# A change to a kernel

A Trainium2 kernel in Tile for eight cores. Each change is traced through the code before it is run; then its result is given, and at the end why.

## The inputs

From the reference program:

~~~python
D_MODEL = 1024
BATCH = 1
SEQ = 1024
DEPTH = 1
HEAD_DIM = 64
A_HEADS = 8
A_WIDTH = A_HEADS * HEAD_DIM
B_HEADS = 8
B_WIDTH = B_HEADS * HEAD_DIM
B_KV = 2
B_HPG = B_HEADS // B_KV
KV_W = B_KV * HEAD_DIM
N_GATES = B_HEADS * 3
CHUNK = 128
L_CMP = 32
STRIDE_CMP = 16
CMP_HIDDEN = 256
L_SEL = 64
N_SEL = 16
WIN = 512
Q_BLOCK = 128
ROPE_THETA = 10000.0
N_GROUPS = 4
EXPERTS_PER_GROUP = 4
N_EXPERTS = N_GROUPS * EXPERTS_PER_GROUP
TOP_K_IN_GROUP = 2
D_FF_EXPERT = 512
D_PLE = 256
EPS = 1e-6
NEG = -1e30
FORCE = 1e6
OFF_Q = 2 * A_WIDTH
OFF_KV = OFF_Q + B_WIDTH
OFF_GATE = OFF_KV + 6 * KV_W
D_IN = OFF_GATE + N_GATES
kernel_name = 'hymba_gmlp_nsa_hiermoe_ple'
~~~

The reference program's inputs, by name, type and shape, before any split over the cores:

~~~text
x: bfloat16 [1, 1024, 1024]
p: bfloat16 [1, 1, 1024, 256]
norm_mix: bfloat16 [1, 1024]
w_in: bfloat16 [1, 1024, 2328]
gmlp_v_norm: bfloat16 [1, 512]
gmlp_w_s: bfloat16 [1, 8, 128, 128]
gmlp_b_s: bfloat16 [1, 8, 128]
cmp_pe_k: bfloat16 [1, 32, 64]
cmp_w1_k: bfloat16 [1, 2048, 256]
cmp_w2_k: bfloat16 [1, 256, 64]
cmp_pe_v: bfloat16 [1, 32, 64]
cmp_w1_v: bfloat16 [1, 2048, 256]
cmp_w2_v: bfloat16 [1, 256, 64]
out_norm_a: bfloat16 [1, 512]
out_norm_b: bfloat16 [1, 512]
w_o: bfloat16 [1, 1024, 1024]
norm_moe: bfloat16 [1, 1024]
router_group: bfloat16 [1, 1024, 4]
router_expert: bfloat16 [1, 1024, 16]
moe_w_gate: bfloat16 [1, 16, 1024, 512]
moe_w_up: bfloat16 [1, 16, 1024, 512]
moe_w_down: bfloat16 [1, 16, 512, 1024]
norm_ple: bfloat16 [1, 1024]
w_ple_proj: bfloat16 [1, 256, 1024]
w_ple_gate: bfloat16 [1, 1024, 1024]
norm_final: bfloat16 [1024]
~~~

## The kernel

This version passes the check below. Parts that the changes do not touch are left out, as marked.

~~~python
import contextlib
import numpy as np
import ml_dtypes
import concourse.bass as bass
from concourse import mybir
from concourse.libnrt import PhysicalAddress, get_dma_mask_from_physical, logical_to_physical_core_id
F32 = mybir.dt.float32
F16 = mybir.dt.float16
BF = mybir.dt.bfloat16
I32 = mybir.dt.int32
U32 = mybir.dt.uint32
ACT = mybir.ActivationFunctionType
ALU = mybir.AluOpType
AX = mybir.AxisListType
GROUPS = [list(range(8))]
EPS = 1e-6
NEGV = -1e30
NT = 11
def input_shard_spec():
    c8 = ("core_a", "core_b", "hbm")
    return {
        "x": (None, c8, None),
        "p": (None, None, c8, None),
        "moe_w_gate": (None, None, None, c8),
        "moe_w_up": (None, None, None, c8),
        "moe_w_down": (None, None, c8, None),
    }
def _consts():
    P = 128
    ident = np.eye(P, dtype=np.float32)
# ... lines 31 to 43 left out
    end = np.arange(128) * 16 + 31
# ... lines 45 to 52 left out
    def pack(d, dt):
        off, cols = {}, 0
        for n, a in d.items():
            off[n] = (cols, a.shape[1])
            cols += a.shape[1]
        return np.ascontiguousarray(np.concatenate(list(d.values()), 1).astype(dt)), off
    return csn, pack(f16, np.float16), pack(bf, ml_dtypes.bfloat16), pack(f32, np.float32)
def kernel(tc, ins, outs):
# ... lines 61 to 74 left out
    with es:
        sb = es.enter_context(tc.sbuf_pool(name="sb", bufs=1))
        wk = es.enter_context(tc.sbuf_pool(name="wk", bufs=2))
        ps = es.enter_context(tc.psum_pool(name="ps", bufs=1))
        dr = es.enter_context(tc.tile_pool(name="dr", bufs=1, space=bass.MemoryType.DRAM))
        def psA(dt=F32, shape=(128, 1024)):
            return ps.tile(list(shape), dt, tag="A", name="psA", bufs=2)
        def psT(dt=F16, shape=(128, 8, 128)):
            return ps.tile(list(shape), dt, tag="T", name="psT", bufs=2)
        def psO(dt=F32, shape=(128, 512)):
            return ps.tile(list(shape), dt, tag="O", name="psO", bufs=2)
        mh = sb.tile([128, 4], F32, name="mh")
        nc.gpsimd.memset(mh[:], -0.5)
        def rstd(dst, src):
            nc.vector.tensor_scalar_add(dst, src, EPS)
            nc.gpsimd.tensor_tensor(dst, dst, mh[:, 0:dst.shape[1]], ALU.pow)
        def ld(**kw):
            return tc.keep_in_program_order(nc.sync.dma_start(**kw))
        xb = sb.tile([128, 1024], BF, name="xb")
        K16 = sb.tile([128, c16.shape[1]], F16, name="K16")
        KB = sb.tile([128, cbf.shape[1]], BF, name="KB")
        K32 = sb.tile([128, c32.shape[1]], F32, name="K32")
        cst = sb.tile([128, 128], F16, name="cst")
        gmix = sb.tile([128, 8], BF, name="gmix")
        w_in = ins["w_in"][0].rearrange("(p k) c -> p k c", k=8)
        wkv = sb.tile([128, 8, 792], BF, name="wkv", tag="W1")
        wq = sb.tile([128, 8, 512], BF, name="wq", tag="X5")
        wuv = sb.tile([128, 2, 8, 512], BF, name="wuv", tag="W3")
        wu, wv = wuv[:, 0], wuv[:, 1]
        w1t = sb.tile([128, 2, 16, 256], BF, name="w1t", tag="W2")
        w1k, w1v = w1t[:, 0], w1t[:, 1]
        w1 = {"k": w1k, "v": w1v}
        def k32(n):
            o, w = o32[n]
            return K32[:, o:o + w]
        def k16(n):
            o, w = o16[n]
            return K16[:, o:o + w]
        def kb(n):
            o, w = obf[n]
            return KB[:, o:o + w]
        ld(out=xb[:], in_=ins["x"][0])
        idm = sb.tile([128, 384], BF, name="idm")
        identb, maskC, maskW = idm[:, 0:128], idm[:, 128:256], idm[:, 256:384]
        ld(out=idm[:], in_=dib[:, :])
        ld(out=K16[:], in_=d16[:, :])
        ld(out=gmix[:], in_=ins["norm_mix"][0].rearrange("(p k) -> p k", k=8))
        for h in range(2):
            ld(out=wq[:, 4 * h:4 * h + 4], in_=w_in[:, 4 * h:4 * h + 4, 1024:1536])
        ld(out=cst[:], in_=dcs[bass.ds(pid * 128, 128), :])
        for h in range(2):
            ld(out=wkv[:, 4 * h:4 * h + 4, 0:512], in_=w_in[:, 4 * h:4 * h + 4, 1536:2048])
        ld(out=wkv[:, :, 512:792], in_=w_in[:, :, 2048:2328])
        peT = sb.tile([128, 2, 128], BF, name="peT")
        nc.gpsimd.memset(peT[:], 0.0)
        ld(out=w1k, in_=ins["cmp_w1_k"][0].rearrange("(l p) h -> p l h", p=128))
        for a, kv in enumerate("kv"):
            ld(out=peT[0:16, a], in_=ins["cmp_pe_" + kv][0].rearrange("(l two) d -> l (two d)", two=2))
        w2 = sb.tile([128, 2, 2, 128], BF, name="w2")
        nc.gpsimd.memset(w2[:], 0.0)
        def gate(*aps):
            with tc.issue_after(cc.last_trigger.ins):
                for ap in aps:
                    nc.gpsimd.memset(ap, 0.0)
        wz = sb.tile([128, 512], BF, name="wz")
        nc.vector.memset(wz[:], 0.0)
        def warm(n, eng=nc.tensor):
            pz0 = psO()
            for r in range(n):
                eng.matmul(pz0[:], lhsT=wz[:, 0:128], rhs=wz[:], start=(r == 0), stop=(r == n - 1))
        warm(8)
        ssx = sb.tile([128, 1], F32, name="ssx")
        rsx = sb.tile([128, 2], F32, name="rsx")
        gm32 = sb.tile([128, 8], F32, name="gm32")
        nc.vector.tensor_copy(gm32[:], gmix[:])
        pt = psT(BF)
        for k in range(8):
            nc.tensor.transpose(pt[:, k], xb[:, k::8], identb)
        xT = sb.tile([128, 8, 128], F16, name="xT", tag="Y4")
        nc.vector.tensor_mul(xT[:], pt[:], gm32[:, :, None].to_broadcast([128, 8, 128]))
        junk = wk.tile([128, 1024], BF, name="junk", bufs=1)
# ... lines 156 to 158 left out
        cst2 = sb.tile([128, 128], F32, name="cst2")
        warm(8)
        def proj(out, w, lo, n):
            for k in range(8):
                nc.tensor.matmul(out, lhsT=xT[:, k], rhs=w[:, k, lo:lo + n], start=(k == 0), stop=(k == 7))
        def rope(out, z, H, tag, dup=False):
            t1 = wk.tile([128, H, 64], F16, name="t1" + tag, bufs=1)
            t2 = wk.tile([128, H, 64], F16, name="t2" + tag, bufs=1)
            nc.vector.tensor_mul(t1[:], z, cst2[:, None, 0:64].to_broadcast([128, H, 64]))
            nc.vector.tensor_mul(t2[:, :, 0:32], z[:, :, 32:64], cst2[:, None, 64:96].to_broadcast([128, H, 32]))
            nc.vector.tensor_mul(t2[:, :, 32:64], z[:, :, 0:32], cst2[:, None, 96:128].to_broadcast([128, H, 32]))
            if dup:
                nc.vector.tensor_add(out, t1[:, :, None, :].to_broadcast([128, H, 2, 64]),
                                     t2[:, :, None, :].to_broadcast([128, H, 2, 64]))
            else:
                nc.vector.tensor_add(out, t1[:], t2[:])
        kskw = sb.tile([128, 2, 2, 64], F16, name="kskw")
        kcvc = sb.tile([128, 2, 2, 64], F16, name="kcvc")
        vvS = sb.tile([128, 8, 131], F16, name="vvS")
        kkS = sb.tile([128, 8, 128], F16, name="kkS", tag="Y1")
        q2S = sb.tile([128, 8, 2, 128], F16, name="q2S", tag="X4")
        abS = sb.tile([128, 8, 64], F16, name="abS", tag="Q1")
        vv = sb.tile([128, 8, 131], F16, name="vv")
        kk = sb.tile([128, 8, 128], F16, name="kk", tag="Y2")
        q2 = sb.tile([128, 8, 2, 128], F16, name="q2", tag="X6")
        ab = sb.tile([128, 8, 64], F16, name="ab")
        ob = sb.tile([128, 8, 64], F16, name="ob")
        ohA = sb.tile([128, 9, 4], BF, name="ohA")
        nc.vector.memset(ohA[:, 8], 0.0)
        cbA = sb.tile([128, 8, 5], F32, name="cbA")
        WoA = sb.tile([128, 8, 2, 20], F32, name="WoA", tag="Z2")
        hnD = dr.tile([1024, 1024], BF, name="hnD")
        nc.gpsimd.memset(q2S[:], 0.0)
        c1 = contextlib.ExitStack()
        cc = c1.enter_context(tc.collective(replica_groups=GROUPS, sems=10, shared_outs=[
            kk[:], vv[:], q2[:], ab[:], ob[:], ohA[:], cbA[:], WoA[:], hnD[:]]))
        sems = list(cc.sems)
        def a2a(dst, src):
            sem = sems.pop()
            cc.remote_dma_broadcast_einops(dst, src, remote_sem=sem, rearrange="R p S f -> S p R f")
            cc.wait_inc(sem, 16, acquire=[dst])
        def allg(dst, src, out=None):
            sem = sems.pop()
            cc.remote_dma_broadcast_einops(dst, src, remote_sem=sem, repeat="R p f -> S p R f")
            cc.wait_inc(sem, 16, acquire=[dst if out is None else out])
        pq = psA()
        proj(pq[:, 0:512], wq, 0, 512)
# ... lines 206 to 208 left out
        with tc.high_priority():
            qd = sb.tile([128, 8, 2, 64], F16, name="qd", tag="Z1")
# ... lines 211 to 213 left out
                nc.tensor.transpose(ptq[:, h], qd[:, h].rearrange("p a d -> p (a d)"), k16("ident"))
# ... lines 215 to 217 left out
        def spread(z):
            return z.rearrange("p (g d) -> p g d", g=2)[:, :, None, :].to_broadcast([128, 2, 4, 64])
        def vslot(lo, hi):
            return vvS[:, :, lo:hi].rearrange("p (g r) d -> p g r d", g=2)
# ... lines 222 to 228 left out
                nc.tensor.transpose(pt[:, g], kskw[:, g].rearrange("p a d -> p (a d)"), k16("ident"))
# ... lines 230 to 237 left out
        ld(out=w1v, in_=ins["cmp_w1_v"][0].rearrange("(l p) h -> p l h", p=128))
        for a, kv in enumerate("kv"):
            ld(out=w2[:, a, :, 0:64], in_=ins["cmp_w2_" + kv][0].rearrange("(a p) d -> p a d", p=128))
        bsr = sb.tile([128, 128], BF, name="bsr")
        nc.gpsimd.memset(bsr[:], 0.0)
        gvb = sb.tile([128, 512], BF, name="gvb")
        wsr = sb.tile([128, 8, 128], BF, name="wsr", tag="Y5")
        gmoe = sb.tile([128, 8], BF, name="gmoe")
        rr = sb.tile([128, 8, 20], BF, name="rr")
        woh = sb.tile([128, 1024], BF, name="woh", tag="Z1")
        ld(out=KB[:], in_=dbf[:, :])
        ld(out=rr[:, :, 0:4], in_=ins["router_group"][0].rearrange("(k p) e -> p k e", p=128))
        ld(out=rr[:, :, 4:20], in_=ins["router_expert"][0].rearrange("(k p) e -> p k e", p=128))
        ld(out=gmoe[:], in_=ins["norm_moe"][0].rearrange("(k p) -> p k", p=128))
# ... lines 252 to 255 left out
        pc = psO(F32, (128, 2, 2, 64))
# ... lines 257 to 261 left out
        xs_ = sb.tile([128, 2, 8, 18], F16, name="xs_")
# ... lines 263 to 271 left out
        bc = sb.tile([128, 2, 2], F32, name="bc")
# ... lines 273 to 286 left out
        wor = sb.tile([128, 2, 4, 1024], BF, name="wor", tag="W5")
        wgu = sb.tile([128, 2, 16, 8, 64], BF, name="wgu")
        gate(wuv[0:1, 0, 0, 0:1], wuv[0:1, 1, 0, 0:1])
        ld(out=wv, in_=w_in[:, :, 512:1024])
        ld(out=wu, in_=w_in[:, :, 0:512])
        ld(out=gvb[:], in_=ins["gmlp_v_norm"][0:1, :].to_broadcast([128, 512]))
        ld(out=wsr[:], in_=ins["gmlp_w_s"][0].rearrange("h t s -> t h s"))
        E8 = sb.tile([128, 512], BF, name="E8")
        ld(out=E8[:], in_=de8[:, :])
        ld(out=bsr[0:8], in_=ins["gmlp_b_s"][0])
        gcat = sb.tile([128, 2, 4], BF, name="gcat")
        for a, nm in enumerate("ab"):
            ld(out=gcat[:, a], in_=ins["out_norm_" + nm][0].rearrange("(k p) -> p k", k=4))
            ld(out=wor[:, a], in_=ins["w_o"][0, 512 * a:512 * a + 512, :].rearrange("(k p) c -> p k c", k=4))
        ld(out=K32[:], in_=did[:, :])
        gmb = sb.tile([128, 1024], BF, name="gmb")
        ld(out=gmb[:], in_=ins["norm_moe"][0:1, :].to_broadcast([128, 1024]))
        for e in range(16):
            ld(out=wgu[:, 0, e], in_=ins["moe_w_gate"][0, e].rearrange("(p k) f -> p k f", k=8))
            ld(out=wgu[:, 1, e], in_=ins["moe_w_up"][0, e].rearrange("(p k) f -> p k f", k=8))
        gc32 = sb.tile([128, 2, 4], F32, name="gc32")
        gmo32 = sb.tile([128, 8], F32, name="gmo32")
        rr32 = sb.tile([128, 8, 20], F32, name="rr32")
        kcp = sb.tile([128, 128], F16, name="kcp")
        vcp = sb.tile([128, 64], F16, name="vcp")
        nc.gpsimd.memset(kcp[:], 0.0)
        nc.gpsimd.memset(vcp[:], 0.0)
        class Pinned:
            def __init__(self, eng):
                self.eng = eng
            def __getattr__(self, name):
                f = getattr(self.eng, name)
                return lambda *a, **k: tc.keep_in_program_order(f(*a, **k))
        te, ae, ve = nc.tensor, nc.scalar, nc.vector
        tp, vp, ap_ = Pinned(nc.tensor), Pinned(nc.vector), Pinned(nc.scalar)
        def compressed():
            abc = sb.tile([128, 8, 64], F16, name="abc")
            nc.vector.tensor_copy(abc[:].rearrange("p c (r s) -> p c r s", s=8), ab[:].rearrange("p r (c s) -> p c r s", s=8))
            hh_ = sb.tile([128, 2, 2, 63], F32, name="hh_")
# ... lines 326 to 328 left out
            gg = sb.tile([128, 2, 2, 128], F16, name="gg")
# ... lines 330 to 338 left out
        vug = sb.tile([128, 2, 512], F32, name="vug", tag="X2")
        vg, ug = vug[:, 0], vug[:, 1]
        ssv = sb.tile([128, 2], F32, name="ssv")
        oaT = sb.tile([128, 4, 128], F16, name="oaT")
        hA = sb.tile([128, 1024], F32, name="hA", tag="X4")
        wsT = sb.tile([128, 8, 128], BF, name="wsT")
        wsm = sb.tile([128, 8, 128], BF, name="wsm", tag="Y3")
        nc.gpsimd.tensor_mul(wsm[:], wsr[:], kb("tril")[:, None, :].to_broadcast([128, 8, 128]))
        def gm_uv():
            for w, g in ((wv, vg), (wu, ug)):
                pz = psT(F32, (128, 512))
                for k in range(8):
                    te.matmul(pz[:], lhsT=xT[:, k], rhs=w[:, k], start=(k == 0), stop=(k == 7))
                ae.activation(g, pz[:], ACT.Gelu_apprx_tanh, scale=rsx[:, 0:1])
        def gm_w():
            pw = psT(BF)
            for h in range(8):
                te.transpose(pw[:, h], wsm[:, h], identb)
            ae.copy(wsT[:], pw[:])
            jv = wk.tile([128, 1024], BF, name="junk", bufs=1)
            ae.activation(jv[:, 0:512], vg, ACT.Square, scale=512.0 ** -0.5, accum_out=ssv[:, 0:1])
            rstd(ssv[:, 0:1], ssv[:, 0:1])
            vn = sb.tile([128, 512], F16, name="vn")
            nc.gpsimd.tensor_mul(vn[:], vg, gvb[:])
            return vn
        def gm_mix(vn):
            vn2 = sb.tile([128, 512], F16, name="vn2", tag="Q3")
# ... lines 366 to 370 left out
            oa = sb.tile([128, 512], F32, name="oa")
            ve.tensor_mul(oa[:], pm[:], ug)
            jv = wk.tile([128, 1024], BF, name="junk", bufs=1)
            ae.activation(jv[:, 0:512], oa[:], ACT.Square, scale=512.0 ** -0.5, accum_out=ssv[:, 1:2])
            rstd(ssv[:, 1:2], ssv[:, 1:2])
            oan = sb.tile([128, 512], F16, name="oan", tag="Q3")
# ... lines 377 to 379 left out
        def gm_o(oan):
            pt = psT()
            for k in range(4):
                te.transpose(pt[:, k], oan[:, k * 128:(k + 1) * 128], k16("ident"))
            ve.tensor_mul(oaT[:], pt[:, 0:4], gc32[:, 0, :, None].to_broadcast([128, 4, 128]))
        def gm_p(half):
            sl = slice(half * 512, (half + 1) * 512)
            pH = psT(F32, (128, 512))
            for k in range(4):
                te.matmul(pH[:], lhsT=oaT[:, k], rhs=wor[:, 0, k, sl], start=(k == 0), stop=False)
            te.matmul(pH[:], lhsT=identb, rhs=xb[:, sl], start=False, stop=True)
            ae.copy(hA[:, sl], pH[:])
        W3 = sb.tile([128, 2, 4, 3, 20], BF, name="W3t", tag="Q1")
        R3 = sb.tile([128, 8, 3, 20], BF, name="R3")
        lA = sb.tile([128, 20], F32, name="lA")
        rem = sb.tile([128, 8, 20], F32, name="rem")
        def split3(dst, src, rem):
            for t in range(3):
                nc.gpsimd.tensor_copy(dst[:, :, t], src)
                if t < 2:
                    nc.gpsimd.tensor_sub(rem, src, dst[:, :, t])
                    src = rem
        def sum3(out, pL):
            nc.vector.reduce_sum(out, pL.rearrange("p (t e) -> p e t", t=3), axis=AX.X)
        def x_r():
            nc.gpsimd.tensor_copy(gmo32[:], gmoe[:])
            nc.gpsimd.tensor_mul(rr32[:], rr[:], gmo32[:, :, None].to_broadcast([128, 8, 20]))
            split3(R3[:], rr32[:], rem[:])
            pt = psT(BF)
            for k in range(8):
                te.transpose(pt[:, k], xb[:, k * 128:(k + 1) * 128], identb)
            xTb = sb.tile([128, 8, 128], BF, name="xTb", tag="Y1")
            ae.copy(xTb[:], pt[:])
            return xTb
        def x_l(xTb):
            pL = psT(F32, (128, 60))
            for k in range(8):
                te.matmul(pL[:], lhsT=xTb[:, k], rhs=R3[:, k].rearrange("p t e -> p (t e)"), start=(k == 0), stop=(k == 7))
            sum3(lA[:], pL[:])
        def wo_t():
            pt = psT(BF)
            for k in range(8):
                te.transpose(pt[:, k], woh[:, k * 128:(k + 1) * 128], identb)
            woT = sb.tile([128, 8, 192], BF, name="woT", tag="W1")
            nc.scalar.copy(woT[:, :, 0:128], pt[:])
            nc.gpsimd.tensor_copy(woT[:, :, 128:192], woT[:, :, 0:64])
            return woT
        def wo_r(woT):
            pw = psT(F32, (128, 2, 60))
            for half in range(2):
                for k in range(8):
                    te.matmul(pw[:, half], lhsT=woT[:, k, 64 * half:64 * half + 128], rhs=R3[:, k].rearrange("p t e -> p (t e)"),
                              start=(k == 0), stop=(k == 7))
            wow = sb.tile([128, 2, 20], F32, name="wow")
            for half in range(2):
                sum3(wow[:, half], pw[:, half])
            allg(WoA[:].rearrange("p r a e -> p r (a e)"), wow[:].rearrange("p a e -> p (a e)"))
        def wo_3():
            for a in range(2):
                for b in (0, 64):
                    split3(W3[b:b + 64, a], WoA[b:b + 64, b // 64::2, (b // 64 + a) % 2, :], rem[b:b + 64, 0:4])
        def oa_r():
            pL = psT(F32, (128, 60))
            for k in range(4):
                te.matmul(pL[:], lhsT=oaT[:, k], rhs=W3[:, 0, k].rearrange("p t e -> p (t e)"), start=(k == 0), stop=(k == 3))
            la2 = sb.tile([128, 20], F32, name="la2")
            sum3(la2[:], pL[:])
            nc.vector.tensor_add(lA[:], lA[:], la2[:])
        obS = sb.tile([128, 8, 64], F16, name="obS")
        st = {}
        def s_sel(i):
            S = psA()
            nm = wk.tile([128, 1], F32, name="nms")
# ... lines 453 to 462 left out
            P = wk.tile([128, 1024], F16, name="Psel", bufs=3)
            den = wk.tile([128, 3], F32, name="den", bufs=3)
# ... lines 465 to 467 left out
        def s_win(i):
            S = psA()
            nm = wk.tile([128, 2], F32, name="nmw")
# ... lines 471 to 493 left out
            P = wk.tile([128, 768], F16, name="Pwin")
# ... lines 495 to 498 left out
        def t_unit(kind, i):
            P, js, b, vo = st[(kind, i)]
            pt = psT()
            n = len(js)
            for a in range(n):
                te.transpose(pt[:, a], P[:, a * 128:(a + 1) * 128], k16("ident"))
            PT = wk.tile([128, 8, 128], F16, name="PT" + kind)
            if kind == "sel":
                ve.tensor_copy(PT[:, 0:n], pt[:, 0:n])
            else:
                ae.copy(PT[:, 0:n], pt[:, 0:n])
            st[("pt", kind, i)] = PT
        def v_unit(kind, i):
            P, js, b, vo = st[(kind, i)]
            PT = st[("pt", kind, i)]
# ... lines 514 to 522 left out
            if kind == "win":
                co = wk.tile([128, 3], F32, name="co")
# ... lines 525 to 527 left out
                w3 = wk.tile([128, 3, 64], F32, name="w3")
# ... lines 529 to 531 left out
        def su(kd, i):
            (s_sel if kd == "sel" else s_win)(i)
        A, B = "sel", "win"
# ... lines 535 to 561 left out
        wd = sb.tile([128, 8, 1024], BF, name="wd", tag="W2")
        ld(out=wd[0:64], in_=ins["moe_w_down"][0].rearrange("(pr two) f d -> two f pr d", two=2)[0])
        a2a(ob[:], obS[:])
        gate(wd[64:65, 0, 0:1])
        ld(out=wd[64:128], in_=ins["moe_w_down"][0].rearrange("(pr two) f d -> two f pr d", two=2)[1])
        warm(10)
        ssb = sb.tile([128, 1], F32, name="ssb")
        obv = ob[:].rearrange("p h d -> p (h d)")
        jb = wk.tile([128, 1024], BF, name="junk", bufs=1)
        h32 = sb.tile([128, 1024], F32, name="h32", tag="X6")
        hnb = sb.tile([128, 1024], BF, name="hnb", tag="Y3")
        ssh = sb.tile([128, 2], F32, name="ssh")
        rsh = sb.tile([128, 1], F32, name="rsh")
        lr = sb.tile([128, 20], F32, name="lr")
        with tc.high_priority():
# ... lines 577 to 579 left out
                nc.tensor.transpose(pt[:, k], obv[:, k * 128:(k + 1) * 128], k16("ident"))
            obT = sb.tile([128, 4, 128], F16, name="obT")
# ... lines 582 to 594 left out
            gm = sb.tile([128, 1], F32, name="gm")
            nc.vector.tensor_reduce(gm[:], lr[:, 0:4], AX.X, ALU.max)
            ge = sb.tile([128, 4], F32, name="ge")
            nc.vector.tensor_scalar(ge[:], lr[:, 0:4], gm[:], None, ALU.is_ge)
            gs = sb.tile([128, 4], F32, name="gs")
            nc.vector.tensor_tensor_scan(gs[:], k32("one")[:, 0:4], ge[:], 0.0, ALU.mult, ALU.add)
            oh = sb.tile([128, 4], BF, name="oh")
# ... lines 602 to 608 left out
        for half in range(2):
# ... lines 610 to 614 left out
        wpg = sb.tile([128, 8, 1024], BF, name="wpg", tag="W1")
        with tc.high_priority():
# ... lines 617 to 621 left out
            cmp = sb.tile([128, 4, 8], F32, name="cmp")
            nc.vector.tensor_tensor(cmp[:], pR[:, 8, :, None].to_broadcast([128, 4, 8]),
                                    k32("m128")[:, None, :].to_broadcast([128, 4, 8]), ALU.is_gt)
            nt = sb.tile([128, 5], F32, name="nt")
            nc.vector.memset(nt[:, 0:1], 0.0)
            nc.vector.reduce_sum(nt[:, 1:5], cmp[:], axis=AX.X)
            cs = sb.tile([128, 5], F32, name="cs")
            nc.vector.tensor_tensor_scan(cs[:], k32("one"), nt[:], 0.0, ALU.mult, ALU.add)
            sl4 = sb.tile([128, 8, 4], F32, name="sl4")
# ... lines 631 to 633 left out
            slot = sb.tile([128, 8], F32, name="slot")
            nc.vector.reduce_sum(slot[:], sl4[:], axis=AX.X)
            si = sb.tile([128, 8], I32, name="si")
            nc.vector.tensor_copy(si[:], slot[:])
            sp = sb.tile([128, 2, 8], I32, name="sp")
            nc.vector.tensor_single_scalar(sp[:, 0], si[:], 127, ALU.bitwise_and)
            nc.vector.tensor_single_scalar(sp[:, 1], si[:], 1920, ALU.bitwise_and)
            sf = sb.tile([128, 2, 8], F32, name="sf")
            lastd = nc.vector.tensor_copy(sf[:], sp[:])
            J = sb.tile([128, 8, NT], F16, name="J")
            nc.vector.tensor_tensor(J[:], k32("i128")[:, None, :].to_broadcast([128, 8, NT]),
                                    sf[:, 1, :, None].to_broadcast([128, 8, NT]), ALU.is_equal)
            Jt = sb.tile([128, 8, NT], F16, name="Jt")
            nc.vector.tensor_tensor(Jt[:], J[:], k32("tok1")[:, :, None].to_broadcast([128, 8, NT]), ALU.mult)
            Ap = sb.tile([128, 8, 128], F16, name="Ap")
# ... lines 649 to 653 left out
            idg = sb.tile([128, NT], U32, name="idg")
            nc.vector.tensor_scalar(idg[:], pI[:], 1.0, 0.0, ALU.subtract, ALU.max)
        lg = sb.tile([128, 20], F32, name="lg")
        with tc.issue_after(lastd.ins):
            nc.vector.tensor_scalar_mul(lg[:], lr[:], rsh[:])
        ngm = sb.tile([128, 1], F32, name="ngm")
        nc.vector.tensor_reduce(ngm[:], lg[:, 0:4], AX.X, ALU.max, negate=True)
        eg = sb.tile([128, 4], F32, name="eg")
        sg_ = sb.tile([128, 1], F32, name="sg_")
        nc.scalar.activation(eg[:], lg[:, 0:4], ACT.Exp, bias=ngm[:], accum_out=sg_[:])
        pen = sb.tile([128, 4], F32, name="pen")
        nc.vector.tensor_scalar(pen[:], oh[:], 1.0, 1e30, ALU.subtract, ALU.mult)
        lm = sb.tile([128, 4, 4], F32, name="lm")
        nc.vector.tensor_tensor(lm[:], lg[:, 4:20].rearrange("p (a b) -> p a b", a=4),
                                pen[:, :, None].to_broadcast([128, 4, 4]), ALU.add)
        m8 = sb.tile([128, 8], F32, name="m8")
        lmf = lm[:].rearrange("p a b -> p (a b)")
        nc.vector.max(m8[:], lmf)
        nm1 = sb.tile([128, 1], F32, name="nm1")
        nc.vector.tensor_scalar_mul(nm1[:], m8[:, 0:1], -1.0)
        ee = sb.tile([128, 16], F32, name="ee")
        nc.scalar.activation(ee[:], lmf, ACT.Exp, bias=nm1[:])
        cm = sb.tile([128, 16], F32, name="cm")
        s2 = sb.tile([128, 1], F32, name="s2")
        nc.vector.scalar_tensor_tensor(cm[:], lmf, m8[:, 1:2], ee[:], ALU.is_ge, ALU.mult, accum_out=s2[:])
        nc.vector.tensor_mul(s2[:], s2[:], sg_[:])
        nc.vector.reciprocal(s2[:], s2[:])
        c4 = sb.tile([128, 4], F32, name="c4")
        nc.vector.reduce_sum(c4[:], cm[:].rearrange("p (a b) -> p b a", a=4), axis=AX.X)
        cb = sb.tile([128, 5], F32, name="cb")
        nc.vector.tensor_scalar(cb[:, 0:4], c4[:], s2[:], rsh[:], ALU.mult, ALU.mult)
        nc.gpsimd.tensor_copy(cb[:, 4:5], rsh[:])
        sdum = sb.tile([128, 4], F32, name="sdum")
        nc.scalar.activation(sdum[:], cm[:, 0:4], ACT.Silu)
        allg(cbA[:], cb[:])
        c1.close()
        gcmp = sb.tile([128, NT, 3], F32, name="gcmp")
        nc.vector.tensor_tensor(gcmp[:], k32("iota11")[:, :, None].to_broadcast([128, NT, 3]),
                                cs[:, None, 1:4].to_broadcast([128, NT, 3]), ALU.is_ge)
        gj = sb.tile([128, NT], F32, name="gj")
        nc.vector.reduce_sum(gj[:], gcmp[:], axis=AX.X)
        gji = sb.tile([128, NT], I32, name="gji")
        nc.vector.tensor_copy(gji[:], gj[:])
        pad = sb.tile([128, NT], F32, name="pad")
        nc.vector.tensor_scalar(pad[:], pI[:], 0.5, 5000.0, ALU.is_lt, ALU.mult)
        ids = sb.tile([128, NT], U32, name="ids")
        nc.vector.scalar_tensor_tensor(ids[:], pI[:], 1.0, pad[:], ALU.subtract, ALU.add)
        Cp = sb.tile([128, 8, 5, NT], F16, name="Cp", tag="Z2")
        vp.tensor_tensor(Cp[:], J[:, :, None, :].to_broadcast([128, 8, 5, NT]),
                         cbA[:, :, :, None].to_broadcast([128, 8, 5, NT]), ALU.mult)
        cS = sb.tile([128, 5, NT], F32, name="cS")
        wpp = sb.tile([128, 2, 1024], BF, name="wpp", tag="X5")
        pown = sb.tile([128, 256], BF, name="pown")
        gpl = sb.tile([128, 8], BF, name="gpl", tag="Y2")
        gfb = sb.tile([128, 1024], BF, name="gfb", tag="Y5")
        wpgv = ins["w_ple_gate"][0].rearrange("(k p) c -> p k c", p=128)
        def after(ins_, *aps):
            with tc.issue_after(ins_):
                for ap in aps:
                    nc.gpsimd.memset(ap, 0.0)
        def prefetch(j, g):
            if j in (2, 3, 4, 5):
                k = 2 * (j - 2)
                after(g, wpg[0:1, k, 0:1])
                ld(out=wpg[:, k:k + 2], in_=wpgv[:, k:k + 2])
            elif j == 6:
                after(g, wpp[0:1, 0, 0:1], pown[0:1, 0:1], gpl[0:1, 0:1], gfb[0:1, 0:1])
                ld(out=wpp[:], in_=ins["w_ple_proj"][0].rearrange("(a p) c -> p a c", p=128))
                ld(out=pown[:], in_=ins["p"][0, 0])
                ld(out=gpl[:], in_=ins["norm_ple"][0].rearrange("(k p) -> p k", p=128))
                ld(out=gfb[:], in_=ins["norm_final"][None, :].to_broadcast([128, 1024]))
        yD = dr.tile([1024, 1024], BF, name="yD")
        tl = {}
        def m_in(j):
            xs = wk.tile([128, 1024], BF, name="xs", tag="Psel", bufs=3)
            g = nc.gpsimd.indirect_dma_start(out=xs[:], out_offset=None, in_=hnD[:],
                                             in_offset=bass.IndirectOffsetOnAxis(ap=idg[:, j:j + 1], axis=0))
            prefetch(j, g.ins)
            tl["xs", j] = xs
            return g.ins
        def m_t(j):
            xs = tl["xs", j]
            pt = psT(BF)
            for k in range(8):
                tp.transpose(pt[:, k], xs[:, k::8], identb)
            xg = wk.tile([128, 8, 128], BF, name="xg", tag="PTsel")
            (vp if j < 3 else nc.vector).tensor_copy(xg[:], pt[:])
            tl["xg", j] = xg
        def m_gr(j):
            with tc.issue_after(tl["last"].ins):
                tl["gr", j] = nc.tensor.value_load(gji[0:1, j:j + 1], min_val=0, max_val=3)
        def m_up(j):
            gr = tl["gr", j]
            xg = tl["xg", j]
            p1 = psO(F32, (128, 2, 4, 64))
            for k in range(8):
                m = tp.matmul(p1[:], lhsT=xg[:, k], rhs=wgu[:, :, bass.ds(gr * 4, 4), k, :], start=(k == 0), stop=(k == 7))
                if k == 3:
                    tl["last"] = m
                    if j + 1 < NT:
                        m_gr(j + 1)
            sg = wk.tile([128, 4, 64], F32, name="sg")
            nc.scalar.activation(sg[:], p1[:, 0], ACT.Silu, scale=cS[:, 4, j:j + 1])
            uc = wk.tile([128, 4, 64], F32, name="uc")
            nc.vector.tensor_mul(uc[:], p1[:, 1], cS[:, 0:4, j, None].to_broadcast([128, 4, 64]))
            hd = wk.tile([128, 4, 64], BF, name="hd")
            nc.vector.tensor_mul(hd[:], uc[:], sg[:])
            tl["hd", j] = hd
        def m_hT(j):
            pt = psT(BF, (128, 2, 128))
            hdf = tl["hd", j][:].rearrange("p a b -> p (a b)")
            for a in range(2):
                tp.transpose(pt[:, a], hdf[:, a * 128:(a + 1) * 128], identb)
            hd_T = wk.tile([128, 2, 128], BF, name="hd_T")
            nc.scalar.copy(hd_T[:], pt[:])
            tl["hT", j] = hd_T
        def m_down(j):
            gr, hd_T = tl["gr", j], tl["hT", j]
            ys = wk.tile([128, 1024], BF, name="ys", tag="PTwin")
            py = psA()
            for half in range(2):
                sl = slice(half * 512, (half + 1) * 512)
                for a in range(2):
                    tp.matmul(py[:, sl], lhsT=hd_T[:, a],
                                         rhs=wd[:, bass.ds(gr * 2 + a, 1), sl].rearrange("p a b -> p (a b)"),
                                         start=(a == 0), stop=(a == 1))
            nc.scalar.copy(ys[:], py[:])
            nc.gpsimd.indirect_dma_start(out=yD[:], out_offset=bass.IndirectOffsetOnAxis(ap=ids[:, j:j + 1], axis=0),
                                         in_=ys[:], in_offset=None, bounds_check=1023, oob_is_err=False)
        with tc.issue_after(m_in(0)):
            warm(10, tp)
        pC = psO(F32, (128, 5, NT))
        for r in range(8):
            tl["last"] = tp.matmul(pC[:], lhsT=Ap[:, r], rhs=Cp[:, r], start=(r == 0), stop=(r == 7))
        vp.tensor_copy(cS[:], pC[:])
        m_in(1)
        m_in(2)
# ... lines 791 to 794 left out
        fA = sb.tile([128, 4, 8, 256], BF, name="fA", tag="W5")
        for j in range(NT):
            if j + 3 < NT:
                with tc.issue_after(m_in(j + 3)):
                    nc.gpsimd.memset(fA[:, j // 2, 4 * (j % 2):4 * (j % 2) + 4].bitcast(F32), 0.0)
            if j + 2 < NT:
                m_t(j + 2)
            m_hT(j)
            if j + 1 < NT:
                m_up(j + 1)
            m_down(j)
        pq = psT(BF, (128, 2, 128))
        for a in range(2):
            nc.tensor.transpose(pq[:, a], pown[:, a * 128:(a + 1) * 128], identb)
        pTt = sb.tile([128, 2, 128], BF, name="pTt")
        nc.scalar.copy(pTt[:], pq[:])
        ppj = sb.tile([128, 1024], BF, name="ppj", tag="X4")
        for half in range(2):
            sl = slice(half * 512, (half + 1) * 512)
            pp = psO()
            for a in range(2):
                nc.tensor.matmul(pp[:], lhsT=pTt[:, a], rhs=wpp[:, a, sl], start=(a == 0), stop=(a == 1))
            nc.scalar.activation(ppj[:, sl], pp[:], ACT.Copy, scale=0.5)
        warm(26)
        yr = sb.tile([128, 4, 8, 256], BF, name="yr", tag="W3")
        with tc.collective(replica_groups=GROUPS, shared_outs=[yr[:], fA[:]], sems=8) as cc:
            for pc in range(4):
                cc.remote_dma_broadcast_einops(
                    yr[:, pc], yD[:, pc * 256:(pc + 1) * 256].rearrange("(s p) d -> p s d", p=128),
                    remote_sem=cc.sems[pc], rearrange="R p S f -> S p R f")
                cc.wait_inc(cc.sems[pc], 16, acquire=[yr[:, pc]])
            h2 = sb.tile([128, 1024], F32, name="h2", tag="X1")
            hbT = sb.tile([128, 8, 128], BF, name="hbT", tag="Y4")
            ss2 = sb.tile([128, 4], F32, name="ss2")
            rs2 = sb.tile([128, 1], F32, name="rs2")
            j2 = wk.tile([128, 1024], BF, name="junk", bufs=1)
            pgs = [psA(F32, (128, 512)) for _ in range(2)]
            def t_sum(pc):
                sl = slice(pc * 256, (pc + 1) * 256)
                py = psO(F32, (128, 256))
                for r in range(8):
                    tp.matmul(py[:], lhsT=identb, rhs=yr[:, pc, r], start=(r == 0), stop=(r == 7))
                vp.tensor_add(h2[:, sl], py[:], h32[:, sl])
                nc.scalar.activation(j2[:, sl], h2[:, sl], ACT.Square, scale=1.0 / 32.0, accum_out=ss2[:, pc:pc + 1])
            def t_tr(pc):
                pt = psT(F32, (128, 2, 128))
                for k in range(2):
                    tp.transpose(pt[:, k], h2[:, pc * 256 + k * 128:pc * 256 + (k + 1) * 128], k32("ident"))
                vp.tensor_mul(hbT[:, 2 * pc:2 * pc + 2], pt[:], gpl[:, 2 * pc:2 * pc + 2, None].to_broadcast([128, 2, 128]))
            def t_gate(pc):
                for oh_ in range(2):
                    for k in range(2 * pc, 2 * pc + 2):
                        tp.matmul(pgs[oh_][:], lhsT=hbT[:, k], rhs=wpg[:, k, oh_ * 512:(oh_ + 1) * 512], start=(k == 0), stop=(k == 7))
            for pc in range(6):
                if pc < 4:
                    t_sum(pc)
                if 1 <= pc < 5:
                    t_tr(pc - 1)
                if pc >= 2:
                    t_gate(pc - 2)
            nc.vector.reduce_sum(rs2[:], ss2[:], axis=AX.X)
            nc.vector.tensor_scalar(rs2[:], rs2[:], EPS, 4.0, ALU.add, ALU.mult)
            nc.gpsimd.tensor_tensor(rs2[:], rs2[:], mh[:, 0:1], ALU.pow)
            gt = sb.tile([128, 1024], BF, name="gt", tag="Y3")
            hg = sb.tile([128, 1024], F32, name="hg", tag="X6")
            ss3 = sb.tile([128, 2], F32, name="ss3")
            rs3 = sb.tile([128, 1], F32, name="rs3")
            for half in range(2):
                sl = slice(half * 512, (half + 1) * 512)
                nc.scalar.activation(gt[:, sl], pgs[half][:], ACT.Tanh, scale=rs2[:])
                vp.scalar_tensor_tensor(gt[:, sl], gt[:, sl], 1.0, ppj[:, sl], ALU.add, ALU.mult)
                vp.tensor_add(h2[:, sl], h2[:, sl], gt[:, sl])
                nc.scalar.activation(j2[:, sl], h2[:, sl], ACT.Square, scale=1.0 / 32.0, accum_out=ss3[:, half:half + 1])
                (nc.gpsimd, nc.vector)[half].tensor_mul(hg[:, sl], h2[:, sl], gfb[:, sl])
            nc.vector.tensor_scalar(rs3[:], ss3[:, 0:1], ss3[:, 1:2], EPS, ALU.add, ALU.add)
            nc.gpsimd.tensor_tensor(rs3[:], rs3[:], mh[:, 0:1], ALU.pow)
            fo = sb.tile([128, 1024], BF, name="fo", tag="Y1")
            for pc in range(4):
# ... lines 873 to 877 left out
            for arm in tc.SwitchCoreId([mybir.EngineType.Pool], n=512):
                me = arm.logical % 8
                phys = [logical_to_physical_core_id(arm.logical - me + r, arm.node_id_4) for r in range(8)]
                home = PhysicalAddress.from_phys(phys[0], node_id=arm.node_id_4)
                masks = [get_dma_mask_from_physical(c, home.phys) for c in phys]
                for pc in range(4):
                    cc.remote_dma(fA[:, pc, me], fo[:, pc * 256:(pc + 1) * 256], remote_sem=cc.sems[4 + pc],
                                  pid=home.pnc, routing_id=home.rid, dma_engine_mask=masks[me])
                    if me == 0:
                        cc.wait_inc(cc.sems[4 + pc], sum(bin(m).count("1") for m in masks), acquire=[fA[:, pc]])
        for pc in range(4):
            nc.sync.dma_start(out=outs[0][0].rearrange("(n p) d -> p n d", p=128)[:, :, pc * 256:(pc + 1) * 256],
                              in_=fA[:, pc])
~~~

## The check

Each version is built for the chip and then run in the instruction-level simulator with its race detector on. The run must end, and the outputs must be finite and agree with the reference within bounds. A version can fail by a data race, a semaphore race, a deadlock, NaN or inf, wrong values, a read of memory that it has not written, or a refusal by the build. The simulator fills memory that was never written with NaN and refuses most reads of bytes that still belong to an earlier tile. Tile gives a tile its slot at its first write; tiles of one tag take their slots in the order in which the code first writes them, while other ready work may be reordered; a deadlock over slots is found when the kernel is built.

## Change 1, to the kernel above

~~~diff
--- before.py
+++ after.py
@@ -285,7 +285,7 @@
                     ph[:, :, :, 8 * g:8 * g + 8].rearrange("p b h s -> p (b h) s")[:, None].to_broadcast([128, 4, 4, 8]))
         a2a(ab[:], abS[:])
         wor = sb.tile([128, 2, 4, 1024], BF, name="wor", tag="W5")
-        wgu = sb.tile([128, 2, 16, 8, 64], BF, name="wgu")
+        wgu = sb.tile([128, 2, 8, 8, 2, 64], BF, name="wgu")
         gate(wuv[0:1, 0, 0, 0:1], wuv[0:1, 1, 0, 0:1])
         ld(out=wv, in_=w_in[:, :, 512:1024])
         ld(out=wu, in_=w_in[:, :, 0:512])
@@ -302,8 +302,8 @@
         gmb = sb.tile([128, 1024], BF, name="gmb")
         ld(out=gmb[:], in_=ins["norm_moe"][0:1, :].to_broadcast([128, 1024]))
         for e in range(16):
-            ld(out=wgu[:, 0, e], in_=ins["moe_w_gate"][0, e].rearrange("(p k) f -> p k f", k=8))
-            ld(out=wgu[:, 1, e], in_=ins["moe_w_up"][0, e].rearrange("(p k) f -> p k f", k=8))
+            ld(out=wgu[:, 0, e // 2, :, e % 2], in_=ins["moe_w_gate"][0, e].rearrange("(p k) f -> p k f", k=8))
+            ld(out=wgu[:, 1, e // 2, :, e % 2], in_=ins["moe_w_up"][0, e].rearrange("(p k) f -> p k f", k=8))
         gc32 = sb.tile([128, 2, 4], F32, name="gc32")
         gmo32 = sb.tile([128, 8], F32, name="gmo32")
         rr32 = sb.tile([128, 8, 20], F32, name="rr32")
@@ -681,7 +681,7 @@
         c4 = sb.tile([128, 4], F32, name="c4")
         nc.vector.reduce_sum(c4[:], cm[:].rearrange("p (a b) -> p b a", a=4), axis=AX.X)
         cb = sb.tile([128, 5], F32, name="cb")
-        nc.vector.tensor_scalar(cb[:, 0:4], c4[:], s2[:], rsh[:], ALU.mult, ALU.mult)
+        nc.vector.tensor_scalar_mul(cb[:, 0:4], c4[:], s2[:])
         nc.gpsimd.tensor_copy(cb[:, 4:5], rsh[:])
         sdum = sb.tile([128, 4], F32, name="sdum")
         nc.scalar.activation(sdum[:], cm[:, 0:4], ACT.Silu)
@@ -694,6 +694,17 @@
         nc.vector.reduce_sum(gj[:], gcmp[:], axis=AX.X)
         gji = sb.tile([128, NT], I32, name="gji")
         nc.vector.tensor_copy(gji[:], gj[:])
+        ge4 = sb.tile([128, 4], F32, name="ge4")
+        nc.vector.scalar_tensor_tensor(ge4[:], cs[:, 0:4], 128.0, pR[:, 8], ALU.mult, ALU.add)
+        nj4 = sb.tile([128, NT, 4], F32, name="nj4")
+        nc.vector.tensor_tensor(nj4[:], ge4[:, None, :].to_broadcast([128, NT, 4]),
+                                k32("i128")[:, :, None].to_broadcast([128, NT, 4]), ALU.subtract)
+        nc.vector.tensor_scalar(nj4[:], nj4[:], 0.0, 128.0, ALU.max, ALU.min)
+        nc.vector.tensor_mul(nj4[:, :, 1:4], nj4[:, :, 1:4], gcmp[:])
+        nj = sb.tile([128, NT], F32, name="nj")
+        nc.vector.reduce_sum(nj[:], nj4[:], axis=AX.X)
+        nji = sb.tile([128, NT], I32, name="nji")
+        nc.vector.tensor_scalar(nji[:], nj[:], 16.0, None, ALU.max)
         pad = sb.tile([128, NT], F32, name="pad")
         nc.vector.tensor_scalar(pad[:], pI[:], 0.5, 5000.0, ALU.is_lt, ALU.mult)
         ids = sb.tile([128, NT], U32, name="ids")
@@ -733,6 +744,7 @@
             return g.ins
         def m_t(j):
             xs = tl["xs", j]
+            (vp if j < 3 else nc.vector).tensor_scalar_mul(xs[:], xs[:], cS[:, 4, j:j + 1])
             pt = psT(BF)
             for k in range(8):
                 tp.transpose(pt[:, k], xs[:, k::8], identb)
@@ -742,31 +754,38 @@
         def m_gr(j):
             with tc.issue_after(tl["last"].ins):
                 tl["gr", j] = nc.tensor.value_load(gji[0:1, j:j + 1], min_val=0, max_val=3)
+                n = nc.tensor.value_load(nji[0:1, j:j + 1], min_val=16, max_val=128)
+                tl["sr", j] = nc.tensor.shape_register(j % 4)
+                nc.tensor.move_shape([tl["sr", j]], [[(1, n)]])
         def m_up(j):
-            gr = tl["gr", j]
+            gr, sr = tl["gr", j], tl["sr", j]
             xg = tl["xg", j]
-            p1 = psO(F32, (128, 2, 4, 64))
-            for k in range(8):
-                m = tp.matmul(p1[:], lhsT=xg[:, k], rhs=wgu[:, :, bass.ds(gr * 4, 4), k, :], start=(k == 0), stop=(k == 7))
-                if k == 3:
+            cbr = wk.tile([128, 4, 64], F16, name="cbr", bufs=1)
+            nc.vector.tensor_copy(cbr[:], cS[:, 0:4, j, None].to_broadcast([128, 4, 64]))
+            cbT = psT(F32, (128, 2, 128))
+            p1 = psO(F32, (128, 4, 128))
+            for b in range(4):
+                for k in range(8):
+                    w = wgu[:, b // 2, bass.ds(gr * 2 + b % 2, 1), k].rearrange("p a b f -> p (a b f)")
+                    if k == 0:
+                        m = tp.matmul(p1[:, b], lhsT=w, rhs=xg[:, k], start=True, stop=False)
+                    else:
+                        m = tp.matmul(p1[:, b].shape_from_register(sr), lhsT=w, rhs=xg[:, k].shape_from_register(sr),
+                                      start=False, stop=(k == 7))
+                if b == 1:
                     tl["last"] = m
                     if j + 1 < NT:
                         m_gr(j + 1)
-            sg = wk.tile([128, 4, 64], F32, name="sg")
-            nc.scalar.activation(sg[:], p1[:, 0], ACT.Silu, scale=cS[:, 4, j:j + 1])
-            uc = wk.tile([128, 4, 64], F32, name="uc")
-            nc.vector.tensor_mul(uc[:], p1[:, 1], cS[:, 0:4, j, None].to_broadcast([128, 4, 64]))
-            hd = wk.tile([128, 4, 64], BF, name="hd")
-            nc.vector.tensor_mul(hd[:], uc[:], sg[:])
-            tl["hd", j] = hd
-        def m_hT(j):
-            pt = psT(BF, (128, 2, 128))
-            hdf = tl["hd", j][:].rearrange("p a b -> p (a b)")
-            for a in range(2):
-                tp.transpose(pt[:, a], hdf[:, a * 128:(a + 1) * 128], identb)
-            hd_T = wk.tile([128, 2, 128], BF, name="hd_T")
-            nc.scalar.copy(hd_T[:], pt[:])
-            tl["hT", j] = hd_T
+                    for a in range(2):
+                        tp.matmul(cbT[:, a], lhsT=cbr[:, 2 * a:2 * a + 2].rearrange("p a f -> p (a f)"), rhs=k16("ident"),
+                                  start=True, stop=True)
+            sg = wk.tile([128, 2, 128], F32, name="sg")
+            nc.scalar.activation(sg[:], p1[:, 0:2], ACT.Silu)
+            uc = wk.tile([128, 2, 128], F32, name="uc")
+            nc.vector.tensor_mul(uc[:], sg[:], cbT[:])
+            hd = wk.tile([128, 2, 128], BF, name="hd")
+            nc.vector.tensor_mul(hd[:], uc[:], p1[:, 2:4])
+            tl["hT", j] = hd
         def m_down(j):
             gr, hd_T = tl["gr", j], tl["hT", j]
             ys = wk.tile([128, 1024], BF, name="ys", tag="PTwin")
@@ -799,7 +818,6 @@
                     nc.gpsimd.memset(fA[:, j // 2, 4 * (j % 2):4 * (j % 2) + 4].bitcast(F32), 0.0)
             if j + 2 < NT:
                 m_t(j + 2)
-            m_hT(j)
             if j + 1 < NT:
                 m_up(j + 1)
             m_down(j)
@@ -815,46 +833,67 @@
             for a in range(2):
                 nc.tensor.matmul(pp[:], lhsT=pTt[:, a], rhs=wpp[:, a, sl], start=(a == 0), stop=(a == 1))
             nc.scalar.activation(ppj[:, sl], pp[:], ACT.Copy, scale=0.5)
-        warm(26)
-        yr = sb.tile([128, 4, 8, 256], BF, name="yr", tag="W3")
-        with tc.collective(replica_groups=GROUPS, shared_outs=[yr[:], fA[:]], sems=8) as cc:
-            for pc in range(4):
+        warm(15)
+        yr = sb.tile([128, 8192], BF, name="yr", tag="W3")
+        CB = [(0, 128), (128, 256), (384, 256), (640, 256), (896, 128)]
+        NC = len(CB)
+        yrv = [yr[:, 8 * o:8 * (o + w)].rearrange("p (r f) -> p r f", r=8) for o, w in CB]
+        with tc.collective(replica_groups=GROUPS, shared_outs=[yr[:], fA[:]], sems=NC + 4) as cc:
+            for pc, (o, w) in enumerate(CB):
                 cc.remote_dma_broadcast_einops(
-                    yr[:, pc], yD[:, pc * 256:(pc + 1) * 256].rearrange("(s p) d -> p s d", p=128),
+                    yrv[pc], yD[:, o:o + w].rearrange("(s p) d -> p s d", p=128),
                     remote_sem=cc.sems[pc], rearrange="R p S f -> S p R f")
-                cc.wait_inc(cc.sems[pc], 16, acquire=[yr[:, pc]])
+                cc.wait_inc(cc.sems[pc], 16, acquire=[yrv[pc]])
+            sent = cc.last_trigger.ins
             h2 = sb.tile([128, 1024], F32, name="h2", tag="X1")
+            hp = sb.tile([128, 1024], F32, name="hp", tag="X2")
             hbT = sb.tile([128, 8, 128], BF, name="hbT", tag="Y4")
-            ss2 = sb.tile([128, 4], F32, name="ss2")
+            ss2 = sb.tile([128, NC], F32, name="ss2")
             rs2 = sb.tile([128, 1], F32, name="rs2")
             j2 = wk.tile([128, 1024], BF, name="junk", bufs=1)
             pgs = [psA(F32, (128, 512)) for _ in range(2)]
             def t_sum(pc):
-                sl = slice(pc * 256, (pc + 1) * 256)
-                py = psO(F32, (128, 256))
-                for r in range(8):
-                    tp.matmul(py[:], lhsT=identb, rhs=yr[:, pc, r], start=(r == 0), stop=(r == 7))
+                o, w = CB[pc]
+                sl = slice(o, o + w)
+                vp.tensor_add(yrv[pc][:, 4:6], yrv[pc][:, 4:6], yrv[pc][:, 6:8])
+                py = psO(F32, (128, w))
+                for r in range(6):
+                    tp.matmul(py[:], lhsT=identb, rhs=yrv[pc][:, r], start=(r == 0), stop=(r == 5))
                 vp.tensor_add(h2[:, sl], py[:], h32[:, sl])
                 nc.scalar.activation(j2[:, sl], h2[:, sl], ACT.Square, scale=1.0 / 32.0, accum_out=ss2[:, pc:pc + 1])
+                if pc < NC - 1:
+                    with tc.issue_after(sent):
+                        nc.gpsimd.tensor_add(hp[:, sl], h2[:, sl], ppj[:, sl])
             def t_tr(pc):
-                pt = psT(F32, (128, 2, 128))
-                for k in range(2):
-                    tp.transpose(pt[:, k], h2[:, pc * 256 + k * 128:pc * 256 + (k + 1) * 128], k32("ident"))
-                vp.tensor_mul(hbT[:, 2 * pc:2 * pc + 2], pt[:], gpl[:, 2 * pc:2 * pc + 2, None].to_broadcast([128, 2, 128]))
-            def t_gate(pc):
-                for oh_ in range(2):
-                    for k in range(2 * pc, 2 * pc + 2):
-                        tp.matmul(pgs[oh_][:], lhsT=hbT[:, k], rhs=wpg[:, k, oh_ * 512:(oh_ + 1) * 512], start=(k == 0), stop=(k == 7))
-            for pc in range(6):
-                if pc < 4:
-                    t_sum(pc)
-                if 1 <= pc < 5:
+                o, w = CB[pc]
+                n, k0 = w // 128, o // 128
+                pt = psT(F32, (128, n, 128))
+                for k in range(n):
+                    tp.transpose(pt[:, k], h2[:, o + k * 128:o + (k + 1) * 128], k32("ident"))
+                vp.tensor_mul(hbT[:, k0:k0 + n], pt[:], gpl[:, k0:k0 + n, None].to_broadcast([128, n, 128]))
+            def t_gate(k0, k1, half):
+                for k in range(k0, k1):
+                    tp.matmul(pgs[half][:], lhsT=hbT[:, k], rhs=wpg[:, k, half * 512:(half + 1) * 512], start=(k == 0), stop=(k == 7))
+            for pc in range(NC):
+                t_sum(pc)
+                if pc == 0:
+                    warm(4, tp)
+                if pc >= 1:
                     t_tr(pc - 1)
-                if pc >= 2:
-                    t_gate(pc - 2)
+                if 2 <= pc < NC - 1:
+                    o, w = CB[pc - 2]
+                    for half in range(2):
+                        t_gate(o // 128, (o + w) // 128, half)
+            k2 = CB[NC - 3][0] // 128
+            t_gate(k2, 7, 0)
+            t_tr(NC - 1)
+            t_gate(k2, 5, 1)
+            t_gate(7, 8, 0)
+            t_gate(5, 8, 1)
             nc.vector.reduce_sum(rs2[:], ss2[:], axis=AX.X)
             nc.vector.tensor_scalar(rs2[:], rs2[:], EPS, 4.0, ALU.add, ALU.mult)
             nc.gpsimd.tensor_tensor(rs2[:], rs2[:], mh[:, 0:1], ALU.pow)
+            nc.gpsimd.tensor_add(hp[:, CB[-1][0]:], h2[:, CB[-1][0]:], ppj[:, CB[-1][0]:])
             gt = sb.tile([128, 1024], BF, name="gt", tag="Y3")
             hg = sb.tile([128, 1024], F32, name="hg", tag="X6")
             ss3 = sb.tile([128, 2], F32, name="ss3")
@@ -862,8 +901,8 @@
             for half in range(2):
                 sl = slice(half * 512, (half + 1) * 512)
                 nc.scalar.activation(gt[:, sl], pgs[half][:], ACT.Tanh, scale=rs2[:])
-                vp.scalar_tensor_tensor(gt[:, sl], gt[:, sl], 1.0, ppj[:, sl], ALU.add, ALU.mult)
-                vp.tensor_add(h2[:, sl], h2[:, sl], gt[:, sl])
+                vp.tensor_mul(gt[:, sl], gt[:, sl], ppj[:, sl])
+                vp.tensor_add(h2[:, sl], hp[:, sl], gt[:, sl])
                 nc.scalar.activation(j2[:, sl], h2[:, sl], ACT.Square, scale=1.0 / 32.0, accum_out=ss3[:, half:half + 1])
                 (nc.gpsimd, nc.vector)[half].tensor_mul(hg[:, sl], h2[:, sl], gfb[:, sl])
             nc.vector.tensor_scalar(rs3[:], ss3[:, 0:1], ss3[:, 1:2], EPS, ALU.add, ALU.add)
@@ -881,10 +920,10 @@
                 home = PhysicalAddress.from_phys(phys[0], node_id=arm.node_id_4)
                 masks = [get_dma_mask_from_physical(c, home.phys) for c in phys]
                 for pc in range(4):
-                    cc.remote_dma(fA[:, pc, me], fo[:, pc * 256:(pc + 1) * 256], remote_sem=cc.sems[4 + pc],
+                    cc.remote_dma(fA[:, pc, me], fo[:, pc * 256:(pc + 1) * 256], remote_sem=cc.sems[NC + pc],
                                   pid=home.pnc, routing_id=home.rid, dma_engine_mask=masks[me])
                     if me == 0:
-                        cc.wait_inc(cc.sems[4 + pc], sum(bin(m).count("1") for m in masks), acquire=[fA[:, pc]])
+                        cc.wait_inc(cc.sems[NC + pc], sum(bin(m).count("1") for m in masks), acquire=[fA[:, pc]])
         for pc in range(4):
             nc.sync.dma_start(out=outs[0][0].rearrange("(n p) d -> p n d", p=128)[:, :, pc * 256:(pc + 1) * 256],
                               in_=fA[:, pc])
~~~

### Trace

1. The diff, in order.
   - `wgu` becomes `[128, 2, 8, 8, 2, 64]`; its 32 loads are re-indexed.
   - `cb[:, 0:4]` loses its `rsh` factor.
   - New `ge4`, `nj4`, `nj`, `nji` read `cs`, `pR[:, 8]`, `i128`, `gcmp`.
   - `m_t` scales `xs` in place by `cS[:, 4, j]`.
   - `m_gr` loads a count and sets shape register `j % 4`.
   - `m_up` computes transposed outputs in `p1` (tag O), adds `cbr` and `cbT` (tag T), and fills `hT`. `m_hT` goes.
   - In the tail, `yr` is flat with five chunks and 9 semaphores. `hp` is new on tag X2. `t_sum` adds two source pairs in place, and the gate order changes.
   - Output semaphores move to `NC + pc`.

2. Weight layout. Expert 0 goes to pair 0, parity 0; expert 7 to pair 3, parity 1; expert 15 to pair 7, parity 1. The element count is unchanged: 2·16·8·64 = 2·8·8·2·64. With `gr=3`, `b=3`, the read is `wgu[:, 1, ds(7, 1), k]`, flattened to 128 columns (parity, f), which are the up weights of experts 14 and 15. The maximum index is 7 of 8. Output partitions are therefore (parity, f). `wd` holds parity 0 on partitions 0–63 and parity 1 on 64–127, with `pr = gr*2+a`. `hd_T[:, a]` as stationary contracts over exactly those rows.

3. Are the counts right? `cs` is the scan of `nt` with a leading zero, so `cs[g]` is the first tile of group g. The older `cmp` compares `pR[:, 8]` with multiples of 128, so it holds group totals. `J` compares `slot & 1920` with `i128`, so `i128[j] = 128j`. Take totals 300, 0, 500, 224: `cs = 0,3,3,7`, ends 300, 384, 884, 1120.
   - Tile 0: group 0 gives 128; groups 1–3 are masked by `gcmp`. Sum 128.
   - Tile 2: 300−256 = 44.
   - Tile 3: group 0 clamps to 0, group 1 gives 384−384 = 0, group 2 gives 128.
   - Tile 6: 884−768 = 116.
   - Tile 8: group 3 gives 96.
   - Tile 10: 0, raised to 16.
   
   All values lie within the declared 16 to 128. The STT reads one PSUM input, `pR`, and one SBUF input, so it is within the Trainium skill's limit of one PSUM tensor input for a VectorE instruction.

4. Does the later read of `pR` lock a slot? The allocation lines are left out. `ge4` needs only `pR` and `cs`, both made before `Ap` and `pI`; it waits for no later PE work. A later tenant waits for a reader that is already able to run, so the printed lines show no cycle.

5. Shortened matmuls. For each `b`, k=0 writes all 128 columns with `start=True`, and k=1..7 cover only n columns. Columns n..127 hold the k=0 product alone. Are these used? Their slots are empty: `pI` is zero there, `idg` clamps to row 0, and `cS` is zero, so `xs` is multiplied to zero. Their `ids` receive 5000−1, past `bounds_check=1023`. They are written, finite and never scattered.

6. Four groups share one bank: `p1` is 4·128·4 = 2048 bytes. The Trainium skill says that `first_mm` clears the bits of the whole bank and leaves the data. Block 1 starts only after block 0 has ended, so no open partial sum loses its bits. Could ScalarE read `p1[:, 0:2]` while blocks 2 and 3 are written to the same bank? The activation is traced after all 32 matmuls, and Tile serializes same-bank pairs of two engines within a tensor, so it waits for block 3. `hd` reads `p1` after `uc`, which follows `sg`, so ScalarE and VectorE do not meet either.

7. Shape registers. `m_gr(j+1)` is issued behind block 1 of `m_up(j)` and sets register `(j+1)%4`, while blocks 2 and 3 still use `j%4`. Register 0 is set for j=0, 4, 8; j=4 is set during `m_up(3)`, after `m_up(0)`. On the TensorE stream matmuls start in program order. The handle goes through `tl["sr", j]`, set before `m_up(j)` uses it. The call for j=0 is in left-out lines, which must already call `m_gr(0)` because `tl["gr", 0]` is needed. The link from `move_shape` to its users is the builder's; nothing printed contradicts it.

8. Combine weights. `cbr` is `[128, 4, 64]` F16; for a=1, columns 2 and 3 form 128 columns. Multiplying by the F16 identity yields `cbT[(parity, f), token]`, matching `sg`. `uc` has one PSUM input and so has `hd`. Scaling: gate and up both come from `xs·rsh`. Formerly Silu took `rsh` as its scale and the up side took `c·s2·rsh`; the products agree. `cS` is written by `vp.tensor_copy` before any `m_t` call can appear in the left-out lines, since those stand after it.

9. T slots. The order is `pt(j+2)`, `cbT(j+1)`, `pt(j+3)`, `cbT(j+2)`. With two slots, `cbT(j+1)` can take the slot of `cbT(j)`, released by `uc(j)`, whose matmuls came in the previous trip. `pt(j+3)` can take the slot of `pt(j+2)` after the `xg(j+2)` copy, whose PTsel slot is freed by `m_up(j)`. `cbr` with one buffer waits for the previous `cbT` matmuls. `hd(j+2)` takes the slot of `hd(j)` after `m_down(j)`. At j=10 there is no new `m_up`; `m_down(10)` uses the stored `hd`. No cycle arises. Space hardly changes: `hd_T` (2·512 bytes) goes and `cbr` (512 bytes) comes.

10. Tail chunks. Widths 128+256+256+256+128 = 1024, and views `8o` to `8(o+w)` tile 8192 columns without overlap. `yr` equals `wuv`'s 8192 elements. Semaphores 0–4 serve chunks and 5–8 outputs: nine, as allocated, each used once. The in-place add on `yrv[pc][:, 4:6]` follows the acquire of that chunk; peers send each chunk once, so no later remote write meets it. Six matmuls then sum 0–3 and the two pair sums; the extra BF16 rounding is small.

11. Gate order. Trip 2 gates k=0, trip 3 gates k=1,2. Afterwards half 0 takes 3–6, then `t_tr(4)` writes k=7, half 1 takes 3,4, half 0 takes 7, half 1 takes 5–7. Each half covers 0..7 once, starting at 0 and stopping at 7. `hbT` 5,6 come from `t_tr(3)` in trip 4. The O order `py0`, warm, `py1` needs only `vp` adds that come earlier in VectorE's pinned order.

12. `hp`: chunks 0–3 fill columns 0–895 and the last add fills 896–1023, before the final `h2` writes. It is 4096 bytes, the size of `vug`. GpSimd touches only SBUF here. `tanh·ppj + (h2+ppj)` equals the former form. The chunk adds sit behind `sent`, so they do not precede the triggers on that queue.

13. Weighing: no printed line leads to a failure. The riskiest new access is the set of shortened accumulations, closed by the full-width k=0 write with `start=True` and by the zeroed, unscattered padding. What remains are the unseen `pR` slot and the builder's treatment of shape registers. The forecast is a pass.

Verdict before the run: it passes the check (chance of passing: 77 in 100).

### Result

The version passed the check.

## Why change 1 passed

A near version was refused by the build:

~~~text
AssertionError: matmul: the stationary operand (lhsT) lowers to [[44, 128], [11, 2], [0, 64]], which must be a [K, M] pattern with exactly one free dimension (got 3 dims including the partition dim); slice or rearrange lhsT so its free dims merge (the compiler back end: "RHS AP can only have one free dimension")
~~~

From that version to this one (the hunks that bear on the fault; 3 others are left out):

~~~diff
--- before.py
+++ after.py
@@ -286,5 +286,5 @@
         a2a(ab[:], abS[:])
         wor = sb.tile([128, 2, 4, 1024], BF, name="wor", tag="W5")
-        wgu = sb.tile([128, 2, 16, 8, 64], BF, name="wgu")
+        wgu = sb.tile([128, 2, 8, 8, 2, 64], BF, name="wgu")
         gate(wuv[0:1, 0, 0, 0:1], wuv[0:1, 1, 0, 0:1])
         ld(out=wv, in_=w_in[:, :, 512:1024])
@@ -303,6 +303,6 @@
         ld(out=gmb[:], in_=ins["norm_moe"][0:1, :].to_broadcast([128, 1024]))
         for e in range(16):
-            ld(out=wgu[:, 0, e], in_=ins["moe_w_gate"][0, e].rearrange("(p k) f -> p k f", k=8))
-            ld(out=wgu[:, 1, e], in_=ins["moe_w_up"][0, e].rearrange("(p k) f -> p k f", k=8))
+            ld(out=wgu[:, 0, e // 2, :, e % 2], in_=ins["moe_w_gate"][0, e].rearrange("(p k) f -> p k f", k=8))
+            ld(out=wgu[:, 1, e // 2, :, e % 2], in_=ins["moe_w_up"][0, e].rearrange("(p k) f -> p k f", k=8))
         gc32 = sb.tile([128, 2, 4], F32, name="gc32")
         gmo32 = sb.tile([128, 8], F32, name="gmo32")
@@ -714,5 +714,4 @@
                          cbA[:, :, :, None].to_broadcast([128, 8, 5, NT]), ALU.mult)
         cS = sb.tile([128, 5, NT], F32, name="cS")
-        cSh = sb.tile([128, 4, NT], F16, name="cSh")
         wpp = sb.tile([128, 2, 1024], BF, name="wpp", tag="X5")
         pown = sb.tile([128, 256], BF, name="pown")
@@ -762,12 +761,11 @@
             gr, sr = tl["gr", j], tl["sr", j]
             xg = tl["xg", j]
+            cbr = wk.tile([128, 4, 64], F16, name="cbr", bufs=1)
+            nc.vector.tensor_copy(cbr[:], cS[:, 0:4, j, None].to_broadcast([128, 4, 64]))
             cbT = psT(F32, (128, 2, 128))
-            for a in range(2):
-                tp.matmul(cbT[:, a], lhsT=cSh[:, 2 * a:2 * a + 2, j, None].to_broadcast([128, 2, 64]), rhs=k16("ident"),
-                          start=True, stop=True)
             p1 = psO(F32, (128, 4, 128))
             for b in range(4):
                 for k in range(8):
-                    w = wgu[:, b // 2, bass.ds(gr * 4 + 2 * (b % 2), 2), k, :]
+                    w = wgu[:, b // 2, bass.ds(gr * 2 + b % 2, 1), k].rearrange("p a b f -> p (a b f)")
                     if k == 0:
                         m = tp.matmul(p1[:, b], lhsT=w, rhs=xg[:, k], start=True, stop=False)
@@ -779,10 +777,13 @@
                     if j + 1 < NT:
                         m_gr(j + 1)
+                    for a in range(2):
+                        tp.matmul(cbT[:, a], lhsT=cbr[:, 2 * a:2 * a + 2].rearrange("p a f -> p (a f)"), rhs=k16("ident"),
+                                  start=True, stop=True)
             sg = wk.tile([128, 2, 128], F32, name="sg")
             nc.scalar.activation(sg[:], p1[:, 0:2], ACT.Silu)
             uc = wk.tile([128, 2, 128], F32, name="uc")
-            nc.vector.tensor_mul(uc[:], p1[:, 2:4], cbT[:])
+            nc.vector.tensor_mul(uc[:], sg[:], cbT[:])
             hd = wk.tile([128, 2, 128], BF, name="hd")
-            nc.vector.tensor_mul(hd[:], uc[:], sg[:])
+            nc.vector.tensor_mul(hd[:], uc[:], p1[:, 2:4])
             tl["hT", j] = hd
         def m_down(j):
@@ -805,5 +806,4 @@
             tl["last"] = tp.matmul(pC[:], lhsT=Ap[:, r], rhs=Cp[:, r], start=(r == 0), stop=(r == 7))
         vp.tensor_copy(cS[:], pC[:])
-        vp.tensor_copy(cSh[:], cS[:, 0:4])
         m_in(1)
         m_in(2)
~~~

The place where this could most easily have broken is the stationary operand of the new matmuls, which must lower to one free dimension.

The near version passed `cSh[:, 2 * a:2 * a + 2, j, None].to_broadcast([128, 2, 64])` as `lhsT`. Its `cSh` is `[128, 4, NT]` with NT = 11, so the pattern is partition step 44, then step 11 count 2, then step 0 count 64. That is the message's `[[44, 128], [11, 2], [0, 64]]`; the steps 11 and 0 cannot merge. The rule comes from the message.

Here `nc.vector.tensor_copy(cbr[:], cS[:, 0:4, j, None].to_broadcast([128, 4, 64]))` writes the repeated values out, so `cbr[:, 2 * a:2 * a + 2].rearrange("p a f -> p (a f)")` is 128 contiguous columns.

The weight operand would likely have met the same check: the older `[128, 2, 16, 8, 64]` layout puts two experts 512 elements apart around 64-element rows. With `[128, 2, 8, 8, 2, 64]` the parity axis has step 64, so `(a b f)` merges to 128 columns. The near run stopped at the broadcast operand, so this second refusal is not run.

The near code also multiplied `p1[:, 2:4]` by `cbT[:]`, two PSUM inputs in one VectorE instruction. The Trainium skill says the second then reads as zeros. The new order pairs each PSUM input with an SBUF tile.

On a chip. No chip run of this version is shown, and a pass in the simulator leaves that open.

The trace in hindsight. Steps 2 and 8 hold the deciding facts: the flattening of `wgu` to 128 columns, and "columns 2 and 3 form 128 columns" for `cbr`. Neither step names the one-free-dimension rule, and step 13 calls the shortened accumulations the riskiest access, so the nearest break was passed over. The one-PSUM-input check in step 8 was real.

The example in step 3 recounts correctly: with totals "300, 0, 500, 224" the ends are 300, 3·128 + 0 = 384, 3·128 + 500 = 884 and 7·128 + 224 = 1120. 

The pass settles the doubts over the `pR` slot (step 4, left-out allocation), the shape registers (step 7) and the left-out first calls (steps 7 and 8) for the checker.

To carry over. When a matmul's operands are swapped so that weights or a broadcast become stationary, write out the lowered steps and counts of `lhsT` and check that its free dimensions merge into one; check also that each VectorE instruction on the results reads one PSUM tensor at most.
